# A change to a kernel

A Trainium2 kernel in raw Bass. Each change is traced through the code before it is run; then its result is given, and at the end why.

## The inputs

From the reference program:

~~~python
D_MODEL = 1024
BATCH = 1
SEQ = 256
DEPTH = 2
DEC_BATCH = 8
DEC_SEQ = 4
PAST_LEN = 2048
PAGE_SIZE = 128
RET_HEADS = 8
RET_DK = 64
RET_DV = 128
GLA_HEADS = 4
GLA_DK = 128
GLA_DV = 256
GLA_GATE_RANK = 16
GLA_GATE_NORM = 16.0
RWKV_HEADS = 16
RWKV_HD = 64
RWKV_W = RWKV_HEADS * RWKV_HD
RWKV_DECAY_RANK = 64
RWKV_A_RANK = 64
RWKV_GATE_RANK = 128
RWKV_GN_EPS = 64e-5
D_FF = 2816
N_EXPERTS = 8
TOP_K = 2
N_BRANCH = 3
CHUNK = 64
ROPE_BASE = 10000.0
EPS = 1e-6
RET_PROJ = 2 * RET_HEADS * RET_DK + 2 * RET_HEADS * RET_DV
GLA_PROJ = 2 * GLA_HEADS * GLA_DK + 2 * GLA_HEADS * GLA_DV + GLA_GATE_RANK
RWKV_PROJ = 3 * RWKV_W + RWKV_DECAY_RANK + RWKV_A_RANK + RWKV_GATE_RANK
MERGE_COLS = N_BRANCH * D_MODEL
IN_COLS = RET_PROJ + GLA_PROJ + RWKV_PROJ + MERGE_COLS
kernel_name = 'hybrid_retention_rwkv7_gla_decoder_step'
~~~

The reference program's inputs, by name, type and shape:

~~~text
x_prompt: float32 [1, 256, 1024]
x_sample: float32 [8, 4, 1024]
state_ret: float32 [2, 8, 8, 64, 128]
state_gla: float32 [2, 8, 4, 128, 256]
state_rwkv: float32 [2, 8, 16, 64, 64]
state_shift: float32 [2, 8, 3328]
norm_mix: float32 [2, 1024]
norm_ffn: float32 [2, 1024]
w_in: float32 [2, 1024, 12560]
gla_gk_up: float32 [2, 16, 512]
gla_gk_bias: float32 [2, 512]
gla_norm_w: float32 [2, 256]
rwkv_mu: float32 [2, 3328]
rwkv_w0: float32 [2, 1024]
rwkv_w_up: float32 [2, 64, 1024]
rwkv_a0: float32 [2, 1024]
rwkv_a_up: float32 [2, 64, 1024]
rwkv_g_up: float32 [2, 128, 1024]
rwkv_kk_scale: float32 [2, 1024]
rwkv_ka: float32 [2, 1024]
rwkv_rk: float32 [2, 16, 64]
rwkv_ln_w: float32 [2, 1024]
rwkv_ln_b: float32 [2, 1024]
w_branch: float32 [2, 3, 1024, 1024]
w_out: float32 [2, 1024, 1024]
ffn_w1: float32 [1, 1024, 2816]
ffn_w3: float32 [1, 1024, 2816]
ffn_w2: float32 [1, 2816, 1024]
moe_router: float32 [1, 1024, 8]
moe_w1: float32 [1, 8, 1024, 2816]
moe_w3: float32 [1, 8, 1024, 2816]
moe_w2: float32 [1, 8, 2816, 1024]
norm_final: float32 [1024]
~~~

## The kernel

This version passes the check below. Parts that the changes do not touch are left out, as marked.

~~~python
from contextlib import ExitStack, contextmanager
import numpy as np
import concourse.bass as bass
from concourse import mybir
F32 = mybir.dt.float32
U32 = mybir.dt.uint32
U8 = mybir.dt.uint8
ALU = mybir.AluOpType
ACT = mybir.ActivationFunctionType
D = 1024
DEPTH = 2
NP = 256
NB, NT = 8, 4
NS = NB * NT
T = NP + NS
TILE = 128
PAST = 2048
KT = D // 128
RET_H, RET_DK, RET_DV = 8, 64, 128
GLA_H, GLA_DK, GLA_DV, GLA_RANK = 4, 128, 256, 16
RW_H, RW_HD = 16, 64
RW_COLS = 3328
NLORA = 2
RW_SLABS = RW_COLS // 128
# ... lines 25 to 31 stand in the diff
EPS = 1e-6
GN_EPS = 64e-5
KAPPA = float(np.exp(-0.5))
RING = 8
WORK = 16032
S_RET, S_GLA, S_RW, S_SIDE, S_RW_OUT, S_OUT = range(6)
STREAM = ((3, 8), (GLA_H, 6), (GLA_H, 6), (KT, 4), (2, 8), (1, 8))
BASE = tuple(sum(g * n for g, n in STREAM[:p]) for p in range(len(STREAM) + 1))
MIX_SLABS = BASE[-1]
def slabs_of_head(i):
    return i, i + 4, i * 2 + 8, i * 2 + 9, i * 2 + 16, i * 2 + 17
RW_ORDER = tuple(range(6 * i, 6 * i + 6) for i in range(GLA_H))
def rw_place(n):
    return {m: slabs_of_head(i)[j] for i in range(3) for j, m in enumerate(RW_ORDER[i + 1])}[n]
def fills(p, place):
    return sum(g for g, n in STREAM[:p] if place < n)
UP_SLABS = 2 * FT
DOWN_SLABS = 24
FF_SLABS = UP_SLABS + DOWN_SLABS
V_MIX, V_FFN, V_GKB, V_GNW, V_MU, V_W0, V_A0, V_KKS, V_KA, V_RK, V_LNW, V_LNB, NV = (
    0, 8, 16, 20, 22, 48, 56, 64, 72, 80, 88, 96, 104)
LEVELS = (1, 2, 4, 8, 16, 32, 64)
CH = 64
GT = NS // 2
UP = NP + GT + CH
LEVELS64 = LEVELS[:-1]
def constants():
    c = {}
    p = np.arange(128)
    eye = np.eye(128)
    c["ident"] = eye
    c["ones"] = np.ones((128, 128))
    c["eps"] = np.tile(np.array([EPS, 1e-12, GN_EPS, 0.0]), (128, 1))
    c["headones"] = (p[:, None] // 64 == p[None, :] // 64) * 1.0
    c["headmean"] = c["headones"] / RW_HD
# ... lines 67 to 76 left out
    lg = np.log1p(-np.exp2(-5.0 - np.arange(RET_H)))
# ... lines 78 to 82 left out
    dms = np.zeros((128, RET_H, 32))
# ... lines 84 to 104 left out
    c["column"] = np.tile(np.arange(float(CAP)), (128, 1))
# ... lines 106 to 130 left out
class Signals:
    def __init__(self, nc, phase):
        self.nc, self.phase, self.sems = nc, phase, {}
    def __call__(self, name):
        if name not in self.sems:
            self.sems[name] = self.nc.alloc_semaphore(name=f"{self.phase}_{name}")
        return self.sems[name]
@contextmanager
def phase(nc, name):
    with nc.cleanup_on_exit():
        sig = Signals(nc, name)
        with nc.Block() as block:
            yield block, sig
# ... lines 144 to 148 left out
def build(nc, xT_in, w_mix, w_lora, w_rank, w_gkup, vec_in, vecf_in, router_in, w_ff, s_ret, s_gla, s_rw,
# ... lines 150 to 168 left out
    work = sb("work", [128, WORK])
# ... lines 170 to 246 left out
    def load_first_group(sp, p, start=0):
        before = STREAM[p - 1][1] if p else 0
# ... lines 249 to 259 left out
    def load_ff_slab(sp, e, j, s, done, n=KT):
# ... lines 261 to 295 left out
    def retention(nc, block, sig, layer, projected):
# ... lines 297 to 308 left out
        dmP = cst("dmP").rearrange("p (h i) -> p h i", h=RET_H)
        dmS = cst("dmS").rearrange("p (h i) -> p h i", h=RET_H)
# ... lines 311 to 314 left out
        PAIRS = RET_H // 2
        @block.sync
        def _(sp):
            def pair(i, load_next):
                sp.wait_ge(sig("stored"), i * 32 + 32)
                sp.dma_start(st, s_ret[layer, i]).then_inc(sig("state"), 16)
                sp.wait_ge(sig("fin"), i + 1)
                sp.dma_start(ret_p[layer, i], fin).then_inc(sig("stored"), 16)
                sp.wait_ge(sig("stS"), i * 2 + 2)
                sp.dma_start(ret_s[layer, i], st).then_inc(sig("stored"), 16)
                load_next()
            grant(sp, sig("stored"), by=32)
# ... lines 327 to 329 left out
            sp.wait_ge(sig("stored"), PAIRS * 32 + 32)
        @block.tensor
        def _(pe):
            pe.wait_ge(projected("bank_free"), 3 * RING)
            with pe.Fori(0, PAIRS) as i:
                gla = Between([(lambda j=j: (pe.wait_ge(sig("evac"), i * 6 + j + 1), slab_arrived(pe, S_GLA, i, j)),
# ... lines 336 to 340 left out
                gla(KT)
# ... lines 342 to 348 left out
                gla(KT)
# ... lines 350 to 362 left out
                gla(KT)
# ... lines 364 to 376 left out
                gla(2)
# ... lines 378 to 384 left out
                gla(2)
# ... lines 386 to 391 left out
                gla(4)
# ... lines 393 to 403 left out
                gla(KT)
# ... lines 405 to 409 left out
                gla(KT)
        @block.scalar
        def _(act):
            grant(act, sig("evac"), by=2)
            with act.Fori(0, PAIRS) as i:
                def evacuate(j):
                    act.wait_ge(slab_done, i * 6 + (slabs_before(layer, S_GLA) + j + 1))
                    settle(act)
                    nc.scalar.activation(proj[:, slabs_of_head(i)[j], :], B[6 + j % 2][:, 0:T],
                                         ACT.Silu if j >= 4 else ACT.Copy,
                                         scale=1.0 if j else GLA_DK ** -0.5).then_inc(sig("evac"), 1)
# ... lines 421 to 449 left out
        def _(dve):
            grant(dve, sig("y"))
            with dve.Fori(0, PAIRS) as i:
# ... lines 453 to 458 left out
                nc.vector.tensor_tensor(qr, c1[:, 0, :], c2[:, 0, :], ALU.add)
                nc.vector.tensor_tensor(kr, c1[:, 1, :], c2[:, 1, :], ALU.add).then_inc(sig("rot"), 1)
                dve.wait_ge(sig("rot"), i + 1)
                nc.vector.tensor_tensor(qd, qr[:, 128:T], qdec[:, i, :], ALU.mult).then_inc(sig("qd"), 1)
                dve.wait_ge(sig("kT"), i + 1)
                nc.vector.tensor_tensor(ktok, B[4][:, 0:256].rearrange("p (t h d) -> p t h d", t=2, h=2),
                                        rep(wide(cst("kdecP")[:, bass.ds(i * 2, 2)].unsqueeze(2), 64), 1, 2), ALU.mult)
                nc.vector.tensor_tensor(ktokS[0:NS], B[4][0:NS, 256:384].rearrange("p (h d) -> p h d", h=2),
                                        wide(cst("kdecS")[0:NS, bass.ds(i * 2, 2)].unsqueeze(2), 64),
                                        ALU.mult).then_inc(sig("ktok"), 1)
                dve.wait_ge(sig("scores"), i + 1)
                for h in range(2):
                    nc.vector.tensor_tensor(att[:, h], B[h][:, 0:NP].rearrange("p (t q) -> p t q", t=2),
                                            rep(dmP[:, i * 2 + h, :], 1, 2), ALU.mult)
                    ins = nc.vector.tensor_tensor(attS[0:NS, h, :], B[h][0:NS, SAMPLE], dmS[0:NS, i * 2 + h, :],
                                                  ALU.mult)
                ins.then_inc(sig("att"), 1)
                dve.wait_ge(sig("ktok"), i + 1)
                nc.vector.tensor_tensor(kseq[0:NS], rep(ktokS[0:NS].rearrange("p h d -> p (h d)"), 1, NB),
                                        wide(cst("inseq")[0:NS].unsqueeze(2), 128), ALU.mult).then_inc(sig("kseq"), 1)
                dve.wait_ge(sig("mid"), i + 1)
                dve.wait_ge(sig("fin_ps"), i + 1)
                dve.wait_ge(sig("stored"), i * 32 + 32)
                nc.vector.scalar_tensor_tensor(out=fin, in0=mid, scalar=cdec[:, i, 0:1], in1=B[5][:, 0:128],
                                               op0=ALU.mult, op1=ALU.add).then_inc(sig("fin"), 1)
                dve.wait_ge(sig("stS_ps"), i + 1)
                for n in range(2):
                    nc.vector.scalar_tensor_tensor(out=st[:, 4 * n:4 * n + 4, :], in0=st[:, 4 * n:4 * n + 4, :],
                                                   scalar=cdec[:, i, 1:2],
                                                   in1=B[3 + n][:, :].rearrange("p (b d) -> p b d", b=4),
                                                   op0=ALU.mult, op1=ALU.add).then_inc(sig("stS"), 1)
                dve.wait_ge(sig("rs"), i + 1)
                nc.vector.tensor_tensor(c1, o, rs, ALU.mult).then_inc(sig("on"), 1)
                dve.wait_ge(sig("on"), i + 1)
# ... lines 493 to 499 stand in the diff
        dif, fac, ql, kl = w(2, T), w(2, T), w(2, T), w(2, T)
        dend, fend, eb, qb = w(T), w(T), w(T), w(T)
        kend = w(NP + 128)
        eend = w(2, 2 + NB)
        vtok, vtokS = w(2, 256), w(256)
        ktok, ktokS, kseq = w(2, 128), w(128), w(2, 128)
        att, attS = w(2, 128), w(32)
        mid, fin, st = w(256), w(256), w(NB, 256)
        o, osq, lnv, rs = w(2, T), w(2, T), w(T), w(T)
        row, step = w(2, ROW), w(2, ROW)
        B = bank
        NL = len(LEVELS) + 1
        def q(i):
            return proj[:, i, :]
        def k(i):
            return proj[:, i + 4, :]
        def v(i, h):
            return proj[:, 2 * i + 8 + h, :]
        def gate(i):
            return proj[:, 2 * i + 16:2 * i + 18, :]
        def columns(L):
            return T if LEVELS[L - 1] <= 2 else NP
        def buffer(i, L):
            return ((NL - 1) * i + L - 1) % 2
        def copies(ap):
            return ap.rearrange("p (g t) -> p g t", t=NS)
        @block.sync
        def _(sp):
            def next_slab(i, s):
                if i + 1 < GLA_H:
                    sp.wait_ge(slab_done, i * 6 + (slabs_before(layer, S_RW) + s + 1))
                    sp.dma_start(ring[:, s], w_mix[layer, (i + 1) * 6 + (BASE[S_RW] + s)]).then_inc(slab_in[s], 16)
# ... lines 532 to 537 stand in the diff
                if i == GLA_H - 1:
                    load_first_group(sp, S_SIDE)
                sp.wait_ge(sig("fin"), i + 1)
                sp.dma_start(gla_p[layer, i], fin).then_inc(sig("stored"), 16)
                sp.wait_ge(sig("stS"), i * NB + NB)
                sp.dma_start(gla_s[layer, i], st).then_inc(sig("stored"), 16)
                next_slab(i, 5)
            sp.wait_ge(sig("row"), RW_SLABS)
            sp.dma_start(shift_out[layer], kept.shout).then_inc(sig("stored"), 16)
            sp.wait_ge(sig("stored"), GLA_H * 32 + 16)
        @block.tensor
        def _(pe):
            mm, transpose = nc.tensor.matmul, nc.tensor.transpose
            rw = Between([(lambda n=n: (pe.wait_ge(sig("row"), n + 1), slab_arrived(pe, S_RW, n // 6, n % 6)),
                           n % 6, B[6 + n % 2][:, 0:T], hT) for n in range(GLA_H * 6)])
            def scores(i, L):
                if L:
                    pe.wait_ge(sig("lev"), (NL - 1) * i + L)
                    kk, qq = kl[:, buffer(i, L), :], ql[:, buffer(i, L), :]
                else:
                    kk, qq = k(i), q(i)
                if L >= 2:
                    pe.wait_ge(sig("att"), NL * i + L - 1)
                elif i:
                    pe.wait_ge(sig("o"), 2 * i - 1 + L)
                for t in range(2):
                    c = slice(128 * t, 128 * t + 128)
                    last = mm(B[L % 2][:, c], kk[:, c], qq[:, c], start=True, stop=True)
                if L == 0 or LEVELS[L - 1] <= 2:
                    last = mm(B[L % 2][0:NS, 256:288], kk[:, SAMPLE], qq[:, SAMPLE], start=True, stop=True)
                last.then_inc(sig("scores"), 1)
            def square_sum(i):
                pe.wait_ge(sig("o"), 2 * i + 2)
                pe.wait_ge(sig("stS"), NB * i + NB)
                for h in range(2):
# ... lines 573 to 583 left out
                                  start=True, stop=True)
                last.then_inc(sig("vT"), 1)
            def keys_to_tokens(i):
                pe.wait_ge(sig("kend"), i + 1)
                for t in range(3):
                    last = transpose(B[4][:, 128 * t:128 * t + 128], kend[:, 128 * t:128 * t + 128], ident)
                last.then_inc(sig("kT"), 1)
            def prompt_states(i):
                pe.wait_ge(sig("vtok"), i + 1)
                pe.wait_ge(sig("ktok"), i + 1)
                mm(B[5][:, 0:256], ktok[:, 0, :], vtok[:, 0, :], start=True, stop=True).then_inc(sig("mid_ps"), 1)
                mm(B[3][:, 256:512], ktok[:, 1, :], vtok[:, 1, :], start=True, stop=True).then_inc(sig("fin_ps"), 1)
            def output(i, h):
                ob, f = B[h], slice(128 * h, 128 * h + 128)
                if h == 0:
                    pe.wait_ge(sig("qb"), i + 1)
                    pe.wait_ge(sig("mid"), i + 1)
                    pe.wait_ge(sig("state"), i * 16 + 16)
                    pe.wait_ge(sig("att"), NL * i + NL)
                mm(ob[:, 0:128], vtok[:, 0, f], att[:, 0, :], start=True, stop=True)
                mm(ob[:, SAMPLE], vtokS[0:NS, f], attS[0:NS, :], start=True, stop=False)
                for b in range(NB):
                    n = slice(NP + NT * b, NP + NT * b + NT)
                    for c in range(2):
                        mm(heads_of(ob, c)[:, n], st[:, b, 128 * h + 64 * c:128 * h + 64 * c + 64], qb[:, n],
                           start=False, stop=(b == NB - 1))
                mm(ob[:, 128:256], vtok[:, 1, f], att[:, 1, :], start=True, stop=False)
                mm(ob[:, 128:256], mid[:, f], qb[:, 128:256], start=False, stop=True).then_inc(sig("o_ps"), 1)
            def sample_states(i):
                pe.wait_ge(sig("kseq"), i + 1)
                pe.wait_ge(sig("fin"), i + 1)
                for n in range(2):
                    for r in range(4):
                        rows = slice(NS * r, NS * r + NS)
# ... lines 618 to 623 stand in the diff
                    rw(4)
                    if L == 1 and i:
                        square_sum(i - 1)
                    if L == 2:
                        values_to_tokens(i)
                    if L == 3:
                        keys_to_tokens(i)
                    if L == 5:
                        prompt_states(i)
                output(i, 0)
                rw(4)
                output(i, 1)
                rw(4)
                sample_states(i)
                rw(8)
            square_sum(GLA_H - 1)
        @block.scalar
        def _(act):
            ac, cp = nc.scalar.activation, ACT.Copy
            def factors(i, L):
                act.wait_ge(sig("dif"), (NL - 1) * i + L)
                s = LEVELS[L - 1]
                d, f = (x[:, buffer(i, L), 0:columns(L)].rearrange("p (n c s) -> p n c s", c=2, s=s) for x in (dif, fac))
                ac(f[:, :, 0, :], d[:, :, 0, :], ACT.Exp, scale=-1.0)
                ac(f[:, :, 1, :], d[:, :, 1, :], ACT.Exp).then_inc(sig("fac"), 1)
            def decays(i):
                act.wait_ge(sig("dend"), i + 1)
                e = eend[:, i % 2]
                ac(eb, cum[:, i, :], ACT.Exp)
                ac(fend, dend, ACT.Exp)
                ac(e[:, 0:2], cum[:, i, 127:256:128], ACT.Exp)
                ac(e[:, 2:2 + NB], cum[:, i, NP + NT - 1:T:NT], ACT.Exp).then_inc(sig("eb"), 1)
            def rw_row(i, j):
                act.wait_ge(slab_done, i * 6 + (slabs_before(layer, S_RW) + j + 1))
# ... lines 658 to 711 left out
        def _(dve):
            tt, stt, pred = nc.vector.tensor_tensor, nc.vector.scalar_tensor_tensor, nc.vector.copy_predicated
            def distance(i, L):
                n = (NL - 1) * i + L
                if n > 2:
                    dve.wait_ge(sig("fac"), n - 2)
                s = LEVELS[L - 1]
                cc = cum[:, i, 0:columns(L)].rearrange("p (n c) -> p n c", c=2 * s)
                tt(dif[:, buffer(i, L), 0:columns(L)].rearrange("p (n c) -> p n c", c=2 * s), cc,
                   wide(cc[:, :, s - 1:s], 2 * s), ALU.subtract).then_inc(sig("dif"), 1)
            def distance_to_end(i):
                if i:
                    dve.wait_ge(sig("eb"), i)
                for a, n, m in ((0, 128, 2), (NP, NT, NB)):
                    cc, dd = (x[:, a:a + n * m].rearrange("p (m n) -> p m n", n=n) for x in (cum[:, i, :], dend))
                    last = tt(dd, wide(cc[:, :, n - 1:n], n), cc, ALU.subtract)
                last.then_inc(sig("dend"), 1)
            def scale_keys(i):
                dve.wait_ge(sig("eb"), i + 1)
                if i:
                    dve.wait_ge(sig("kT"), i)
                tt(kend[:, 0:NP], k(i)[:, 0:NP], fend[:, 0:NP], ALU.mult)
                tt(copies(kend[:, NP:]), rep(k(i)[:, SAMPLE], 1, 4), rep(fend[:, SAMPLE], 1, 4),
                   ALU.mult).then_inc(sig("kend"), 1)
                tt(qb, q(i), eb, ALU.mult).then_inc(sig("qb"), 1)
            def level_keys(i, L):
                dve.wait_ge(sig("fac"), (NL - 1) * i + L)
                b, cols = buffer(i, L), columns(L)
                tt(ql[:, b, 0:cols], q(i)[:, 0:cols], fac[:, b, 0:cols], ALU.mult)
                tt(kl[:, b, 0:cols], k(i)[:, 0:cols], fac[:, b, 0:cols], ALU.mult).then_inc(sig("lev"), 1)
            def take(i, L):
                ps = B[L % 2]
                both = ps[:, 0:256].rearrange("p (t q) -> p t q", t=2)
                dve.wait_ge(sig("scores"), NL * i + L + 1)
# ... lines 746 to 751 stand in the diff
                    dve.wait_ge(sig("att"), NL * i + L)
                    mask = level_mask(LEVELS[L - 1])
                    if LEVELS[L - 1] <= 2:
                        pred(attS[0:NS], mask[0:NS, 0:NS], ps[0:NS, 256:288])
                    pred(att, rep(mask, 1, 2), both).then_inc(sig("att"), 1)
            def rw_mix(i, j):
                slab = RW_ORDER[i][j]
                dve.wait_ge(sig("row"), i * 6 + j + 3)
                if i:
                    dve.wait_ge(sig("vT"), i)
                mix_row(dve, sig, i * 6 + j + 2, row[:, j % 2], step[:, j % 2], vec[:, V_MU + slab:V_MU + slab + 1],
                        rw_slab(slab))
            def sequence_keys(i):
                dve.wait_ge(sig("ktok"), i + 1)
                tt(kseq, rep(ktokS, 1, 2), wide(cst("inseq4").unsqueeze(2), 128), ALU.mult).then_inc(sig("kseq"), 1)
            def final_state(i):
                dve.wait_ge(sig("mid"), i + 1)
                dve.wait_ge(sig("fin_ps"), i + 1)
                if i:
                    dve.wait_ge(sig("stored"), i * 32)
                stt(out=fin, in0=mid, scalar=eend[:, i % 2, 1:2], in1=B[3][:, 256:512], op0=ALU.mult,
                    op1=ALU.add).then_inc(sig("fin"), 1)
            def new_states(i):
                dve.wait_ge(sig("stS_ps"), i + 1)
                for b in range(NB):
                    n, r = divmod(b, 4)
                    stt(out=st[:, b, :], in0=st[:, b, :], scalar=eend[:, i % 2, 2 + b:3 + b],
                        in1=B[2 + r][:, 256 * n:256 * n + 256], op0=ALU.mult, op1=ALU.add).then_inc(sig("stS"), 1)
            def norm(i):
                dve.wait_ge(sig("rs"), i + 1)
                for h in range(2):
                    last = stt(out=o[:, h, :], in0=o[:, h, :], scalar=vec[:, V_GNW + h:V_GNW + h + 1], in1=rs,
                               op0=ALU.mult, op1=ALU.mult)
# ... lines 785 to 790 stand in the diff
            distance_to_end(0)
            level_keys(0, 1)
            for i in range(GLA_H):
                for L in range(NL):
                    if L + 2 < NL:
                        distance(i, L + 2)
                    take(i, L)
                    if L + 2 < NL:
                        level_keys(i, L + 2)
                    if L == 0 and i:
                        rw_mix(i - 1, 5)
                    if L == 1:
                        scale_keys(i)
                    if L == 2 and i:
                        norm(i - 1)
                    if L == 3:
                        rw_mix(i, 0)
                    if L == 5:
                        rw_mix(i, 1)
                    if L == 6:
                        sequence_keys(i)
                if i + 1 < GLA_H:
                    distance(i + 1, 1)
                final_state(i)
                rw_mix(i, 2)
                if i + 1 < GLA_H:
                    level_keys(i + 1, 1)
                    distance_to_end(i + 1)
                rw_mix(i, 3)
                new_states(i)
                rw_mix(i, 4)
            rw_mix(GLA_H - 1, 5)
            norm(GLA_H - 1)
    def rwkv(nc, block, sig, layer):
        w = Work()
# ... lines 826 to 841 left out
        MT, Sm, Qe, S = w(3, CH), w(3, CH), w(3, CH), w(4, CH)
# ... lines 843 to 853 left out
        SIDE_BANK = bank[6], bank[7]
# ... lines 855 to 880 left out
        def store(sp, i):
            sp.wait_ge(sig("fin"), i + 1)
            sp.dma_start(rw_p[layer, i], fin).then_inc(sig("stored"), 16)
            sp.wait_ge(sig("stn"), i + 1)
            sp.dma_start(rw_s[layer, i], s0d).then_inc(sig("stored"), 16)
        @block.sync
        def _(sp):
# ... lines 888 to 900 left out
            sp.wait_ge(sig("stored"), KT * 32)
        @block.tensor
        def _(pe):
# ... lines 904 to 910 left out
            side = Between([(lambda i=i, j=j: side_wait(i, j), j, SIDE_BANK[j % 2][:, 0:T], (hT, hT, y_ret, y_gla)[j])
# ... lines 912 to 989 left out
            def level_w(i, n):
                pe.wait_ge(sig("X"), i * (nlev + 1) + n + 1)
                if n == 0:
                    pe.wait_ge(sig("AT"), i + 1)
                for c in range(6 if n == 0 else 4):
                    for r in range(2):
                        last = mm(unit(half(W, r), c), half(AT, r)[:, c], half(X, r)[:, c], start=True, stop=True)
                last.then_inc(sig("W1_ps"), 1)
# ... lines 998 to 1085 left out
            def sample_state(i):
                pe.wait_ge(sig("Q"), i + 1)
                pe.wait_ge(sig("seq"), i + 1)
                for b in range(NB // 2):
                    for g, h in TILES:
                        last = mm(unit(half(INTO[g], h), b), half(bkseq, g)[:, b, h], half(UV, g)[:, h],
                                  start=True, stop=True)
                last.then_inc(sig("stn_ps"), 1)
            def output_state(i):
                pe.wait_ge(sig("Sm"), i * 3 + 3)
                for c in range(1, 4):
                    for h in range(2):
                        last = mm(unit(half(OUT[c % 2], h), c), half(Sm, h)[:, c - 1], half(Qe, h)[:, c - 1],
                                  start=False, stop=(c >= 2))
                last.then_inc(sig("o_ps"), 1)
            def mean(i):
                pe.wait_ge(sig("o"), i + 1)
                pe.wait_ge(sig("stn"), i + 1)
                mm(E[:, 0:T], headmean, o, start=True, stop=True).then_inc(sig("mean_ps"), 1)
            def variance(i):
                pe.wait_ge(sig("osq"), i + 1)
                mm(E[:, 0:T], headmean, osq, start=True, stop=True).then_inc(sig("var_ps"), 1)
            lora_up(0)
            side(8)
            key_norm(0)
            side(8)
            bonus_sum(0)
            side(16)
            scores(0)
            scores_rest(0)
            for i in range(KT):
                more = i + 1 < KT
                level_w(i, 0)
                side(3)
                level_x(i, 0)
# ... lines 1121 to 1127 stand in the diff
                level_x(i, 1)
                if i:
                    variance(i - 1)
                k_to_tokens(i)
# ... lines 1132 to 1150 stand in the diff
                key_value(i)
                side(2)
                right_side(i)
                side(2)
                solve(i)
                side(2)
                carry(i)
                output_early(i)
                side(2)
                chain(i, 1)
                side(1)
                chain(i, 2)
                sample_state(i)
# ... lines 1164 to 1173 stand in the diff
            variance(KT - 1)
        @block.scalar
        def _(act):
            cp = ACT.Copy
            def ac(out, in_, func, **kw):
                return nc.scalar.activation(out, in_, func, **kw)
            def sigmoids(i):
                act.wait_ge(sig("up"), i + 1)
                if i:
                    act.wait_ge(sig("rkt"), i)
                if i >= 2:
                    act.wait_ge(sig("y"), i - 1)
                ac(sw, LORA_W[:, 0:T], ACT.Sigmoid, bias=vec[:, V_W0 + i:V_W0 + i + 1])
                ac(a, LORA_A[:, 0:T], ACT.Sigmoid, bias=vec[:, V_A0 + i:V_A0 + i + 1]).then_inc(sig("sw"), 1)
                ac(g[i % 2], LORA_G[:, 0:T], cp).then_inc(sig("g"), 1)
            def gates(i):
                act.wait_ge(slab_done, i * 4 + (slabs_before(layer, S_SIDE) + 2))
                if i:
                    act.wait_ge(sig("side_used"), 2 * i)
                for n in range(2):
                    last = ac(gate[:, n, :], SIDE_BANK[n][:, 0:T], ACT.Sigmoid)
                last.then_inc(sig("gates"), 1)
                nc.scalar.preload_act_table_set("natural_log_exp_and_others")
            def key_scale(i):
                act.wait_ge(sig("kk_ps"), i + 1)
                ac(lnk, P1[:, 0:T], ACT.Ln, bias=tiny).then_inc(sig("lnk"), 1)
                act.wait_ge(sig("lnk"), i + 1)
                ac(rsk, lnk, ACT.Exp, scale=-0.5).then_inc(sig("rsk"), 1)
            def decays(i):
                act.wait_ge(sig("dif"), i + 1)
                ac(e_in, dif, ACT.Exp, scale=-KAPPA)
                ac(e_out, dif, ACT.Exp, scale=KAPPA)
                ac(e_ex, dex, ACT.Exp, scale=-KAPPA).then_inc(sig("e"), 1)
                ac(eend, dend, ACT.Exp, scale=-KAPPA).then_inc(sig("eend"), 1)
# ... lines 1208 to 1215 left out
            def take_w(i, n):
                act.wait_ge(sig("W1_ps"), i * nlev + n + 1)
                k = 6 if n == 0 else 4
                ac(W1[:, 0:k], u(W[:, 0:CH * k], k), cp).then_inc(sig("W1"), 1)
# ... lines 1220 to 1228 left out
                for r in range(2):
                    ac(chunks(o)[:, r::2], chunks(OUT[r])[:, r::2], cp)
                ac(o[:, NP:T].rearrange("p (g t) -> p g t", g=2), SAMPLE_OUT, cp).then_inc(sig("o"), 1)
            def squares(i):
                act.wait_ge(sig("oc"), i + 1)
                ac(osq, oc, ACT.Square).then_inc(sig("osq"), 1)
            def rstd(i):
                act.wait_ge(sig("var_ps"), i + 1)
                ac(lnv, E[:, 0:T], ACT.Ln, bias=gn_eps).then_inc(sig("lnv"), 1)
                act.wait_ge(sig("lnv"), i + 1)
                ac(rs, lnv, ACT.Exp, scale=-0.5).then_inc(sig("rs"), 1)
            ac(th[0:64], lora[0:64, 0, :], ACT.Tanh)
            ac(th[64:128], lora[64:128, 0, :], cp)
            ac(sg, lora[:, 1, :], ACT.Sigmoid).then_inc(sig("th"), 1)
            sigmoids(0)
            gates(0)
            key_scale(0)
            decays(0)
            take_at(0)
            for i in range(KT):
                more = i + 1 < KT
                take_w(i, 0)
                take(i, "v_ps", "vtok", vtok, u(P1[:, 0:6 * CH], 6))
                if i:
                    squares(i - 1)
                take(i, "b_ps", "btok", bPb[:, :, 0], u(P2[:, 0:NP], 4))
                take_w(i, 1)
                if i:
                    rstd(i - 1)
                take(i, "k_ps", "ktok", ktok, u(P3[:, 0:6 * CH], 6))
                take(i, "at_ps", "attok", Rat[:, 0:4, 1], u(E[:, 0:NP], 4))
                take_w(i, 2)
                if more:
                    sigmoids(i + 1)
# ... lines 1263 to 1270 stand in the diff
                take(i, "UV_ps", "UV", UV, u(P2[:, 0:2 * CH], 2))
                outputs(i)
                if more:
                    take_at(i + 1)
            squares(KT - 1)
            rstd(KT - 1)
        @block.vector
        def _(dve):
            tt, stt, ts = nc.vector.tensor_tensor, nc.vector.scalar_tensor_tensor, nc.vector.tensor_scalar
            pred, copy = nc.vector.copy_predicated, nc.vector.tensor_copy
            def then(ins, name, n):
                ins.then_inc(sig(name), 1)
                dve.wait_ge(sig(name), n)
            def col(v, i):
                return vec[:, v + i:v + i + 1]
            def keys(i):
                then(ts(kk, rw_slab(KT + i), col(V_KKS, i), None, ALU.mult), "kk", i + 1)
                tt(kk2, kk, kk, ALU.mult).then_inc(sig("kk2"), 1)
            def cumulate(i):
                dve.wait_ge(sig("sw"), i + 1)
                then(nc.vector.tensor_tensor_scan(cum, keep64, sw, 0.0, ALU.mult, ALU.add), "cum", i + 1)
                for part_of, n, c0, lo, hi in ((chunks, CH, CH // 2 - 1, 0, 4), (seqs, NT, 1, 4, 4 + NB)):
                    cc = part_of(cum)
                    tt(part_of(dif), cc, wide(cc[:, :, c0:c0 + 1], n), ALU.subtract)
                    last = tt(dend[:, lo:hi].unsqueeze(2), cc[:, :, n - 1:n], cc[:, :, c0:c0 + 1], ALU.subtract)
                then(last, "dif0", i + 1)
            def new_keys(i):
                dve.wait_ge(sig("kk_ps"), i + 1)
                then(ts(u1, a, col(V_KA, i), oneka[:, i:i + 1], ALU.mult, ALU.add), "u1", i + 1)
                then(tt(knew, rw_slab(KT + i), u1, ALU.mult), "knew", i + 1)
                tt(dex, dif, sw, ALU.subtract).then_inc(sig("dif"), 1)
                stt(out=rk, in0=knew, scalar=col(V_RK, i), in1=rw_slab(i), op0=ALU.mult,
                    op1=ALU.mult).then_inc(sig("rk"), 1)
            def bonus_of(i):
# ... lines 1305 to 1327 left out
            def decayed_states(i):
                dve.wait_ge(sig("state"), i * 16 + 16)
                dve.wait_ge(sig("ec"), i + 1)
                if i:
                    dve.wait_ge(sig("stored"), i * 32)
# ... lines 1333 to 1398 left out
            def final_state(i):
                dve.wait_ge(sig("S_ps"), i * 3 + 3)
                if i:
                    dve.wait_ge(sig("stored"), i * 32)
                tt(fin, S[:, 3], unit(P1, 2), ALU.add).then_inc(sig("fin"), 1)
                dve.sem_inc(sig("S"), 1)
# ... lines 1405 to 1439 left out
            for i in range(KT):
                more = i + 1 < KT
# ... lines 1442 to 1444 left out
                if more:
# ... lines 1446 to 1452 left out
                if more:
                    cumulate(i + 1)
                level(i, 3)
                if more:
                    new_keys(i + 1)
                level(i, 4)
                if more:
# ... lines 1460 to 1463 left out
                if more:
# ... lines 1465 to 1469 left out
                if more:
# ... lines 1471 to 1473 left out
                if more:
# ... lines 1475 to 1737 left out
                for k in range(KT):
                    dve.wait_ge(sig("square"), k + 1)
                    if k == 0:
                        nc.vector.tensor_copy(sqacc, sq[:, 0, :]).then_inc(sig("added_square"), 1)
                    else:
                        dve.wait_ge(sig("added_square"), k)
                        tt(sqacc, sqacc, sq[:, k % 2, :], ALU.add).then_inc(sig("added_square"), 1)
                    dve.wait_ge(sig("added_square"), k + 1)
                    dve.sem_inc(sig("squares"), 1)
                dve.wait_ge(sig("vec"), 16)
            else:
                dve.sem_inc(sig("squares"), KT)
            dve.wait_ge(sig("rs"), 1)
            for k in range(KT):
                stt(out=hT[:, k, :], in0=xT[:, k, :], scalar=vec[:, V_MIX + k:V_MIX + k + 1], in1=rs, op0=ALU.mult,
                    op1=ALU.mult).then_inc(sig("normed"), 1)
            for s in range(NLORA):
                mix(s)
            dve.wait_ge(sig("z"), 1)
            stt(out=neg, in0=z, scalar=-1.0, in1=z, op0=ALU.mult, op1=ALU.min).then_inc(sig("neg"), 1)
            ts(la, z, 0.0, None, ALU.min).then_inc(sig("minz"), 1)
            dve.wait_ge(sig("minz"), 1)
            dve.wait_ge(sig("lnz"), 1)
            tt(la, la, neg, ALU.subtract).then_inc(sig("ls"), 1)
            dve.wait_ge(sig("ls"), 1)
            ts(la, la, 1.0 / 16.0, None, ALU.mult).then_inc(sig("la"), 1)
            dve.wait_ge(sig("la"), 1)
            if first:
                dve.wait_ge(sig("table"), 16)
            for h in range(GLA_H):
                nc.vector.tensor_tensor_scan(kept.cum[:, h, :], cst("keep"), la[:, h, :], 0.0, ALU.mult, ALU.add)
            if first:
                dve.wait_ge(sig("masks"), 16)
                nc.vector.tensor_copy(masks[:, :], masks32)
# ... lines 1772 to 1780 stand in the diff
        if layer > 0:
            TILES = ((0, 128), (128, 128), (256, 32))
            with phase(nc, f"route{layer}") as (block, sig):
                w = Work()
                htok, slot, gate2 = w(3, D), w(2, 3), w(2, 3)
                lg, best = w(3, NE), w(3, NE)
                pick = w(3, NE).bitcast(U32)
                idx, hot, member, pos = w(3, NE), w(2, 3, NE), w(3, NE), w(3, NE)
                ex, den = w(3, 1), w(3, 1)
                count, npass, more, end, first = w(NE), w(NE), w(NE), w(NE), w(NE)
                over = w(3, NE)
                before, ctlf = w(MAXP, NE), w(MAXP + 1)
                @block.tensor
                def _(pe):
                    for i, (a, n) in enumerate(TILES):
                        for k in range(KT):
                            mm = nc.tensor.matmul(bank[0][0:n, NE * i:NE * i + NE], hT[:, k, a:a + n],
                                                  router[:, k, :], start=(k == 0), stop=(k == KT - 1))
                    mm.then_inc(sig("logits"), 1)
                    for i, (a, n) in enumerate(TILES):
                        for k in range(KT):
                            mm = nc.tensor.transpose(bank[2 + 2 * i + k // 4][0:n, 128 * (k % 4):128 * (k % 4) + 128],
                                                     hT[:, k, a:a + n], ident)
                        mm.then_inc(sig("htok_ps"), 1)
                    pe.wait_ge(sig("member"), 1)
                    for i in range(3):
                        for j in range(i + 1):
                            nc.tensor.matmul(bank[1][:, NE * i:NE * i + NE], ones if j < i else cst("strict"),
                                             member[:, j, :], start=(j == 0), stop=(j == i))
                    for j in range(3):
                        mm = nc.tensor.matmul(bank[1][:, 3 * NE:4 * NE], ones, member[:, j, :],
                                              start=(j == 0), stop=(j == 2))
                    mm.then_inc(sig("rank"), 1)
                @block.scalar
# ... lines 1815 to 1825 left out
                def _(dve):
# ... lines 1827 to 1858 left out
                    then(ts(npass, count, float(CAP), None, ALU.is_gt), "n1")
                    for c in range(2, -(-T // CAP)):
                        then(ts(more, count, float(CAP * c), None, ALU.is_gt), f"more{c}")
                        then(tt(npass, npass, more, ALU.add), f"n{c}")
# ... lines 1863 to 1866 left out
                    then(ts(over, pos, float(CAP), None, ALU.is_ge), "over")
                    then(tt(over, over, rep(first, 1, 3), ALU.mult), "over_pass")
                    then(tt(over, over, rep(cst("iota8"), 1, 3), ALU.add), "pass")
                    then(stt(out=pos, in0=over, scalar=float(CAP), in1=pos, op0=ALU.mult, op1=ALU.add), "pos")
# ... lines 1871 to 1881 left out
            with phase(nc, f"ff{layer}") as (block, sig):
                w = Work()
                htok, slot, gate2 = w(3, D), w(2, 3), w(2, 3)
                pick = w(2, 2, 3, CAP)
                gather, gated = w(3, CAP), w(3, CAP)
                scatters = w(2, T)
                hg, hid = w(KT, CAP), w(FT, CAP)
                act1, oT, otok = w(2, CAP), w(2, CAP), w(2, 128)
# ... lines 1890 to 1921 left out
                def _(pe):
                    mm = nc.tensor.matmul
                    def gather_tokens(n):
                        pe.wait_ge(sig("picked"), n)
                        for k in range(KT):
                            for i in range(3):
                                for c in range(2):
                                    last = mm(HG[k // 4][64 * c:64 * c + 64, CAP * (k % 4):CAP * (k % 4) + CAP],
# ... lines 1930 to 1932 left out
                    def down(p, m):
                        pe.wait_ge(sig("oT"), count(p, KT, m + 1))
                        for c in range(3):
# ... lines 1936 to 1939 left out
                            narrow_products(pe, place(p, j), DOWN[m % 2][:, 0:CAP], hid, n=6 if c == 2 else KT,
                                            k0=KT * c, last=FT)
                    def up(p, n, turn):
# ... lines 1943 to 1945 left out
                        narrow_products(pe, place(p, n), bank[n % 4][:, 0:CAP], hg)
                    def to_tokens(p, m):
                        pe.wait_ge(sig("oT"), count(p, KT, m + 3))
                        pe.wait_ge(sig("otok"), count(p, KT, m + 1))
                        nc.tensor.transpose(OTOK[0:CAP, 0:128], oT[:, m % 2, :], ident).then_inc(sig("otok_ps"), 1)
                    def add_up(p, m):
# ... lines 1952 to 1954 left out
                        mm(ADD[:, 0:T], otok[0:CAP, m % 2, :], scatter_of(p)[0:CAP, :], start=True,
                           stop=True).then_inc(sig("sc_ps"), 1)
                    def scatter_matrix(p):
                        pe.wait_ge(sig("oT"), count(p, KT, 2))
                        pe.wait_ge(sig("picked"), count(p, 1, 1))
                        for i, (a, n) in enumerate(TILES):
                            last = nc.tensor.transpose(SC[0:CAP, a:a + n], gated[0:n, i, :], ident[0:n, 0:n])
# ... lines 1962 to 2000 left out
                def _(act):
                    ac, cp = nc.scalar.activation, ACT.Copy
                    def gathered(n):
                        act.wait_ge(sig("hg_ps"), n)
                        for b in range(2):
                            last = ac(hg[:, 4 * b:4 * b + 4, :], HG[b][:, 0:4 * CAP].rearrange("p (k c) -> p k c", k=4), cp)
                        last.then_inc(sig("hg"), 1)
                    def take_tokens(p, m):
                        act.wait_ge(sig("otok_ps"), count(p, KT, m + 1))
                        act.wait_ge(sig("sc_ps"), count(p, KT, m + 1))
                        ac(otok[0:CAP, m % 2, :], OTOK[0:CAP, 0:128], cp).then_inc(sig("otok"), 1)
                    def expert(p, before=None):
# ... lines 2013 to 2016 left out
                        ac(scatter_of(p)[0:CAP, :], SC[0:CAP, 0:T], cp).then_inc(sig("scatter"), 1)
                        for f in range(FT):
                            act.wait_ge(slab_done, count(p, FF_SLABS, FF0 + 2 * f + 1))
                            act.wait_ge(sig("w3_free"), count(p, FT, f + 1))
                            ac(act1[:, f % 2, :], bank[2 * f % 4][:, 0:CAP], ACT.Silu).then_inc(sig("w1_free"), 1)
                        for m in range(KT):
                            act.wait_ge(slab_done, count(p, FF_SLABS, FF0 + UP_SLABS + 3 * m + 3))
                            ac(oT[:, m % 2, :], DOWN[m % 2][:, 0:CAP], cp).then_inc(sig("oT"), 1)
# ... lines 2025 to 2038 left out
                def _(dve):
# ... lines 2040 to 2044 left out
                    def chosen(n):
# ... lines 2046 to 2048 left out
                        ts(slot, slot, float(-CAP), None, ALU.add).then_inc(sig("picked"), 1)
# ... lines 2050 to 2052 left out
                    def expert(p, before=None):
# ... lines 2054 to 2058 left out
                        for f in range(FT):
                            dve.wait_ge(slab_done, count(p, FF_SLABS, FF0 + 2 * f + 2))
                            dve.wait_ge(sig("w1_free"), count(p, FT, f + 3))
                            tt(hid[:, f, :], bank[(2 * f + 1) % 4][:, 0:CAP], act1[:, f % 2, :],
# ... lines 2063 to 2084 left out
    with phase(nc, "final") as (block, sig):
# ... lines 2086 to 2110 left out
        def _(sp):
            for k in range(0, KT, 2):
                sp.wait_ge(sig("normed"), k + 2)
                sp.dma_start(yT_out[:, k:k + 2, :], hT[:, k:k + 2, :]).then_inc(sig("stored"), 16)
            sp.wait_ge(sig("stored"), 4 * 16)
def kernel(**inputs):
# ... lines 2117 to 2193 left out
    return (yt[:NP].reshape(1, NP, D), yt[NP:].reshape(NB, NT, D),
            r["ret_p"].reshape(DEPTH, 1, RET_H, RET_DK, RET_DV),
            r["gla_p"].reshape(DEPTH, 1, GLA_H, GLA_DK, GLA_DV),
            r["rw_p"].reshape(DEPTH, 1, RW_H, RW_HD, RW_HD).swapaxes(-1, -2), shift[:, 0:1],
            r["ret_s"].transpose(0, 3, 1, 2, 4).reshape(DEPTH, NB, RET_H, RET_DK, RET_DV),
            r["gla_s"].transpose(0, 3, 1, 2, 4),
            r["rw_s"].transpose(0, 3, 1, 2, 4).reshape(DEPTH, NB, RW_H, RW_HD, RW_HD).swapaxes(-1, -2), shift[:, 1:])
~~~

## The check

Each version is built for the chip and then run in the instruction-level simulator with its race detector on. The run must end, and the outputs must be finite and agree with the reference within bounds. A version can fail by a data race, a semaphore race, a deadlock, NaN or inf, wrong values, a read of memory that it has not written, or a refusal by the build. The simulator fills memory that was never written with NaN and refuses most reads of bytes that still belong to an earlier tile.

## Change 1, to the kernel above

~~~diff
--- before.py
+++ after.py
@@ -25,7 +25,7 @@
 FF = 2816
 FT = FF // 128
 NE = 8
-CAP = 96
+CAP = 88
 FIXED = NE - 1
 MAXP = 1 + (2 * T - 1) // CAP
 NFF = NE + 1
@@ -493,7 +493,7 @@
                 dve.wait_ge(sig("gate"), i + 1)
                 nc.vector.tensor_tensor(y_ret[:, bass.ds(i * 2, 2), :], c1, gate,
                                         ALU.mult).then_inc(sig("y"), 1)
-    def gated_linear(nc, block, sig, layer):
+    def gated_linear(nc, block, sig, layer, retained):
         w = Work()
         kept = Kept()
         w.at, cum = kept.end, kept.cum
@@ -532,6 +532,8 @@
             for i in range(GLA_H):
                 if i:
                     sp.wait_ge(sig("stored"), i * 32)
+                else:
+                    sp.wait_ge(retained("y"), RET_H // 2 + 1)
                 sp.dma_start(st, s_gla[layer, i]).then_inc(sig("state"), 16)
                 for s in range(5):
                     next_slab(i, s)
@@ -618,6 +620,7 @@
                         last = mm(B[2 + r][:, 256 * n:256 * n + 256], kseq[rows, n, :], vtokS[rows, :],
                                   start=True, stop=True)
                 last.then_inc(sig("stS_ps"), 1)
+            pe.wait_ge(retained("evac"), 2 + RET_H // 2 * 6)
             for i in range(GLA_H):
                 for L in range(NL):
                     scores(i, L)
@@ -746,6 +749,8 @@
                 if L == 0:
                     if i:
                         dve.wait_ge(sig("o_ps"), 2 * i)
+                    else:
+                        dve.wait_ge(retained("stored"), RET_H // 2 * 32 + 32)
                     tt(attS[0:NS], ps[0:NS, 256:288], ident[0:NS, 0:NS], ALU.mult)
                     tt(att, both, rep(ident, 1, 2), ALU.mult).then_inc(sig("att"), 1)
                 else:
@@ -785,6 +790,7 @@
                 last.then_inc(sig("on"), 1)
                 dve.wait_ge(sig("on"), i + 1)
                 tt(y_gla[:, 2 * i:2 * i + 2, :], o, gate(i), ALU.mult).then_inc(sig("y"), 1)
+            dve.wait_ge(retained("y"), RET_H // 2 + 1)
             nc.vector.memset(row[:, :, 0:1], 0.0).then_inc(sig("zero_col"), 1)
             grant(dve, sig("mixed"), sig("step"), by=2)
             distance(0, 1)
@@ -1121,7 +1127,7 @@
                 if i:
                     mean(i - 1)
                 values_to_tokens(i)
-                side(2)
+                side(1)
                 level_w(i, 1)
                 b_to_tokens(i)
                 side(2)
@@ -1132,19 +1138,19 @@
                 side(2)
                 level_w(i, 2)
                 a_to_tokens(i)
-                side(1)
+                side(2)
                 level_x(i, 2)
                 if more:
                     lora_up(i + 1)
-                side(1)
+                side(2)
                 level_w(i, 3)
                 side(2)
                 level_x(i, 3)
+                side(2)
                 if more:
                     key_norm(i + 1)
+                level_w(i, 4)
                 side(2)
-                level_w(i, 4)
-                side(3)
                 if more:
                     bonus_sum(i + 1)
                 level_x(i, 4)
@@ -1164,10 +1170,9 @@
                 side(1)
                 chain(i, 3)
                 output_state(i)
-                side(1)
+                side(2)
                 if more:
                     scores(i + 1)
-                    side(1)
                     scores_rest(i + 1)
                 side(2)
             mean(KT - 1)
@@ -1263,8 +1268,9 @@
                 take_w(i, 3)
                 if more:
                     gates(i + 1)
+                take_w(i, 4)
+                if more:
                     key_scale(i + 1)
-                take_w(i, 4)
                 if more:
                     decays(i + 1)
                 right_sides(i)
@@ -1772,9 +1778,9 @@
     for layer in range(DEPTH):
         with phase(nc, f"in{layer}") as (block, projected):
             project_in(nc, block, projected, layer)
-            retention(nc, block, Signals(nc, f"ret{layer}"), layer, projected)
-        with phase(nc, f"gla{layer}") as (block, sig):
-            gated_linear(nc, block, sig, layer)
+            retained = Signals(nc, f"ret{layer}")
+            retention(nc, block, retained, layer, projected)
+            gated_linear(nc, block, Signals(nc, f"gla{layer}"), layer, retained)
         with phase(nc, f"rw{layer}") as (block, delta):
             rwkv(nc, block, delta, layer)
             mix_out(nc, block, Signals(nc, f"mix{layer}"), layer, delta)
~~~

### Trace

1. The hunks in order.
   - `CAP` goes from 96 to 88, and with it `MAXP`, the expert tiles and `range(2, -(-T // CAP))`.
   - `gated_linear` takes `retained`, the retention signals.
   - Sync: `retained("y")` is waited before the first `st` load.
   - Tensor: `retained("evac")` is waited before the first `scores`.
   - Vector: `retained("stored")` is waited in `take(0, 0)`, and `retained("y")` before the memset of `row`.
   - rwkv tensor: the `side(n)` counts are redistributed, and `key_norm` stays before `level_w(i, 4)`.
   - rwkv scalar: `take_w(i, 4)` moves ahead of `key_scale(i + 1)`.
   - Driver: retention and GLA share one block, so the phase boundary between them is gone.

2. CAP. `MAXP` was 1 + 575 // 96 = 6 and becomes 1 + 575 // 88 = 7. `-(-288 // 88)` is 4, so the loop runs c = 2 and 3, covering the largest count: 288 is above 264, needing three extra passes. The tables `before` and `ctlf` are sized from `MAXP`. HG columns reach 4 * 88 = 352, within 512 fp32. Row slices `[0:CAP]` start at partition 0, and 88 lies within 128. The slots stay linear: `pos` is `over * CAP + pos`, and `slot` drops by CAP each pass. The control code is not printed; nothing printed needs 96.

3. Wait values at the join. `grant(sig("y"))` gives 1 and four trips of `y` give 4, total 5 = `RET_H // 2 + 1`. `evac` is 2 + 4 * 6 = 26 = `2 + RET_H // 2 * 6`. `stored` is 32 + 4 * 32 = 160 = `RET_H // 2 * 32 + 32`. All three are final totals, so no partial count of several DMAs can satisfy the 160.

4. Could GLA's sync queue overwrite live retention data with `st`? That queue already ended retention with `sp.wait_ge(sig("stored"), PAIRS * 32 + 32)`, so its stores have landed. `y` at 5 means the last vector product has completed, and it comes after `rs`, `gate` and `stS`, whose producers had read their inputs. The load is ordered on both sides.

5. Vector. The wait for y = 5 stands before the memset and before `grant` of `mixed` and `step`. Then come `dif`, `dend`, `ql`, `kl`, and only in `take(0, 0)` the stored = 160 wait. Could the early writes hit retention's `fin` or `st` while the output DMA still reads them? The retention layout is left out. In GLA's own allocation `dif`, `ql`, `kl` and `dend` are at the front, `att`, `mid`, `fin`, `st` behind them and `row` last. The printed lines show no overlap, though they cannot exclude one. The later group is covered by the 160.

6. Scalar has no new wait of its own. `factors` waits for `dif` and `decays` for `dend`, both from vector after y = 5. The row buffers are released by the `mixed` grant, also after it. Scalar's printed GLA writes are therefore behind y; lines 658 to 711 are not shown.

7. Tensor. `scores(0, 0)` reads `k(0)` and `q(0)` from `proj`, which scalar's evacuations write; evac = 26 covers all 24. It writes B[0]. Retention's vector read of B[0] for `att` precedes the tensor work that consumes `att`. `scores(0, 1)` waits for `lev`, and `scores(0, 2)` for `att`, both vector increments after y = 5, so B[1] and the later banks are free by then. B[6] and B[7] were read by the same evacuations. Whether retention's last sum used B[0] and was read after the last evacuation lies in left-out lines. The last `gla(KT)` finishes slab 5 at the end of the trip, so its evacuation is late.

8. Could the join deadlock? Sync stalls on y = 5, which needs retention's tensor, scalar and vector work, and these come earlier on their queues. The stores vector waits for were issued before that stall. Slabs of the first RW group are loaded from the retention side; `next_slab` loads only i + 1. No cycle appears.

9. `side` budget per trip, before `level_x(i, 4)`: 3 + 1 + 2 + 2 + 2 + 2 + 2 + 2 = 16 up to `key_norm`, then 2 after `level_w(i, 4)`, total 18. The old run was 3 + 2 + 2 + 2 + 1 + 1 + 2 + 2 + 3 = 18. The rest is 2 + 2 + 2 + 2 + 1 + 1 + 2 + 2 = 14, total 32 = 4 slabs of 8. The start supplies 8 + 8 + 16 = 32, and seven trips supply 224, which makes 256. Trip 7 asks for more after the list is spent, as it did before.

10. Does scalar's `gates(i + 1)` lock against tensor? It needs two finished side slabs, 16 steps, and these are now all issued before `level_w(i, 4)`. Step 17 reuses a side bank and may await the gates, which await only those 16 and earlier vector use. `take_w(i, 4)` follows gates and needs `level_w(i, 4)`, issued before step 17. `key_scale` needs `kk_ps`, issued earlier still. The chain runs forward.

11. Does the move of `key_scale` open P1? `ac(lnk, P1...)` formerly preceded the W1 increment that `level_x(i, 4)` presumably awaits; now it follows. A later tensor write to P1 must be ordered otherwise. By PSUM's rule in the Trainium skill, a tensor write beside a scalar read in one bank and quadrant collides. `right_sides(i)` comes after `key_scale` and `decays` on scalar, so whatever awaits its output is ordered. Only `bonus_sum`, `key_value` and `right_side` sit before that. `bonus_sum` preceded `level_x(i, 4)` in the old order as well, and so never had that cover. The banks of `key_value` and `right_side` are not printed, so no collision is shown.

12. Vector against the new order: `new_keys(i + 1)` waits for `kk_ps`, issued before `level_w(i, 4)`, and yields `rk` for `bonus_sum`. It needs no `rsk`, so the later `key_scale` does not hold it. No loop there.

13. Weighing. The counts 5, 26 and 160 are exact, the side totals agree, and no printed line shows a fault. The riskiest new access is GLA's reuse of retention's work area and banks, closed by `dve.wait_ge(retained("y"), RET_H // 2 + 1)` and the stored = 160 wait. The residue is a data race on the early vector writes or on P1. The forecast is a pass.

Verdict before the run: it passes the check (chance of passing: 66 in 100).

### Result

The version passed the check.

## Why change 1 passed

A near version failed with a data race:

~~~text
RaceCondition: Single-core race (core 0)
WRITE(work) without proper synchronization with prior op READ(work) which is Activation instruction #121, but this WRITE is only synchronized with Activation instructions through #118. The current op is SDMA packets on HWDGE queue of SP (qSPDynamicHW) engines 0,1,2,3,4,5,6,7,8,9,10,11,12,13,14,15 (#79 on engine 0).
Prior Instruction I-978 : ACT Activation wait:S[ret0_ln]>=R[Activation_tmp_896] out=[dt.float32@work_set+9818:[[16032, 128], [1, 576]]] in=[dt.float32@work_set+9242:[[16032, 128], [1, 576]], 0, -0.5, 0] func=ActivationFunctionType.Exp  update:S[ret0_rs]++1
[cut]
~~~

From that version to this one:

~~~diff
--- before.py
+++ after.py
@@ -533,4 +533,6 @@
                 if i:
                     sp.wait_ge(sig("stored"), i * 32)
+                else:
+                    sp.wait_ge(retained("y"), RET_H // 2 + 1)
                 sp.dma_start(st, s_gla[layer, i]).then_inc(sig("state"), 16)
                 for s in range(5):
@@ -748,4 +750,6 @@
                     if i:
                         dve.wait_ge(sig("o_ps"), 2 * i)
+                    else:
+                        dve.wait_ge(retained("stored"), RET_H // 2 * 32 + 32)
                     tt(attS[0:NS], ps[0:NS, 256:288], ident[0:NS, 0:NS], ALU.mult)
                     tt(att, both, rep(ident, 1, 2), ALU.mult).then_inc(sig("att"), 1)
~~~

The change lets GLA start in retention's block, in the same `work` area. The easiest break is the first `st` load. The SP queue leaves retention after `sp.wait_ge(sig("stored"), PAIRS * 32 + 32)`. That proves the output DMAs landed, and so that `fin` and `stS` were produced. Vector issues both before `dve.wait_ge(sig("rs"), i + 1)`, so `stored` says nothing about the last pair's normalisation.

The near version had no further wait on that queue, though it already held vector's wait for `y`. Its message names that gap: a DMA write on SP's queue to `work` against the Activation `Exp` that reads at 9242 and updates `ret0_rs`, with the write ordered only through Activation #118, not #121. The write is likely `sp.dma_start(st, s_gla[layer, i])`; the message does not print its line.

`sp.wait_ge(retained("y"), RET_H // 2 + 1)` closes it. The value is 1 from `grant`, whose default lies in left-out lines, plus 4 trips, 5. The fifth `y` follows vector's waits for `rs` and `on`, so that `Exp` has finished reading. The deciding rule comes from the code's semaphore chain and the message.

The other added wait, `retained("stored")` at 160, likely keeps vector's `att` writes off bytes that retention's stores still read. A version lacking that wait alone is not shown.

The trace in hindsight. The forecast was right. Step 4 decided it: `y` at 5 comes after `rs`, which is signalled by the very `Exp` in the near version's message. Step 13 is false where it says that vector's waits close the reuse of the work area: the near version held `dve.wait_ge(retained("y"), RET_H // 2 + 1)` and still raced, because SP's queue needs its own wait for `y`. In step 5 the 160 does not cover `row`, whose memset comes before that wait. Step 11's list is too short: `level_x(i, 4)` also sits before `solve`, and it loses the cover that its wait for W1 gave. Recounted: 5, 26 and 160; `MAXP` 6 to 7; side steps 18 and 14, total 32, and 32 + 224 = 256.

Steps 2, 5, 6, 7, 8, 10 and 11 leaned on left-out lines: the routing control code, retention's layout, the side waits, scalar's remaining GLA code, retention's last PSUM readers, the first slab loads and the rwkv banks. The pass settles those doubts in the simulator, including the early `dif` writes, the `scores(0, 0)` write to B[0], and P1 after `key_scale` moved. None of it is run on a chip.

To carry over. When two phases sharing a work area are merged into one block, check for each queue's writes, not only the first, that its waits cover the last use of those bytes on every engine and by every output store; a wait for finished output stores does not cover an activation on a separate branch.
